# A change to a kernel

A Trainium2 kernel in Tile. Each change is traced through the code before it is run; then its result is given, and at the end why.

## The inputs

From the reference program:

~~~python
D_MODEL = 2048
BATCH = 1
SEQ = 512
DEPTH = 1
CHUNK = 64
D_MIX = D_MODEL
D_REC = D_MIX // 2
REC_BLOCKS = 8
REC_BLOCK_W = D_REC // REC_BLOCKS
CONV_W = 4
LRU_C = 8.0
D_ATT = D_MIX - D_REC
HEAD_DIM = 128
N_HEADS = D_ATT // HEAD_DIM
Q_BLOCK = 128
D_FF = -(-8 * D_MODEL // (3 * 256)) * 256
D_IN = 2 * D_REC + 3 * D_ATT + N_HEADS
EPS = 1e-6
kernel_name = "hymba_rglru_fox_adaln_block"
_drawn_inputs = setup_inputs
def setup_inputs(seed: int = 0) -> dict:
    key = jax.random.key(seed)
    ks = jax.random.split(key, 24)
    f32 = jnp.float32
    nrm = lambda k, shape, s: jax.random.normal(k, shape, f32) * s
    a0 = jax.random.uniform(ks[10], (DEPTH, D_REC), f32, 0.9, 0.999)
    return {
        'x': jax.random.normal(ks[0], (BATCH, SEQ, D_MODEL), f32),
        'c': jax.random.normal(ks[1], (BATCH, D_MODEL), f32),
        'w_ada': nrm(ks[2], (DEPTH, D_MODEL, 6 * D_MODEL), 0.5 * D_MODEL ** -0.5),
        'b_ada': nrm(ks[3], (DEPTH, 6 * D_MODEL), 0.02),
        'g_mix': 1.0 + nrm(ks[4], (DEPTH, D_MODEL), 0.02),
        'w_in': nrm(ks[5], (DEPTH, D_MODEL, D_IN), D_MODEL ** -0.5),
        'conv_w': nrm(ks[6], (DEPTH, CONV_W, D_REC), CONV_W ** -0.5),
        'conv_b': nrm(ks[7], (DEPTH, D_REC), 0.02),
        'w_gate_a': nrm(ks[8], (DEPTH, REC_BLOCKS, REC_BLOCK_W, REC_BLOCK_W), REC_BLOCK_W ** -0.5),
        'b_gate_a': nrm(ks[9], (DEPTH, D_REC), 0.02),
        'w_gate_x': nrm(ks[11], (DEPTH, REC_BLOCKS, REC_BLOCK_W, REC_BLOCK_W), REC_BLOCK_W ** -0.5),
        'b_gate_x': nrm(ks[12], (DEPTH, D_REC), 0.02),
        'lru_logit': jnp.log(a0) - jnp.log1p(-a0),
        'b_forget': 2.0 + nrm(ks[13], (DEPTH, N_HEADS), 0.5),
        'g_q': 1.0 + nrm(ks[14], (DEPTH, HEAD_DIM), 0.02),
        'g_k': 1.0 + nrm(ks[15], (DEPTH, HEAD_DIM), 0.02),
        'g_out_rec': 1.0 + nrm(ks[16], (DEPTH, D_REC), 0.02),
        'g_out_att': 1.0 + nrm(ks[17], (DEPTH, D_ATT), 0.02),
        'w_out': nrm(ks[18], (DEPTH, D_MIX, D_MODEL), D_MIX ** -0.5),
        'g_ffn': 1.0 + nrm(ks[19], (DEPTH, D_MODEL), 0.02),
        'w_up': nrm(ks[20], (DEPTH, D_MODEL, 2 * D_FF), D_MODEL ** -0.5),
        'w_down': nrm(ks[21], (DEPTH, D_FF, D_MODEL), D_FF ** -0.5),
    }
def setup_inputs(seed=0):
    import zlib
    import numpy as np
    out = dict(_drawn_inputs(seed))
    spreads = {}
    factors = {'g_mix': 8.0,
     'conv_b': 5.128,
     'b_gate_a': 25.655,
     'b_gate_x': 24.035,
     'g_q': 8.0,
     'g_k': 8.0,
     'g_out_rec': 25.243,
     'g_out_att': 24.831,
     'g_ffn': 8.0}
    for name, (base, spread) in spreads.items():
        noise = np.random.default_rng([zlib.crc32(name.encode()), seed]).standard_normal(out[name].shape)
        drawn = base * np.exp(spread * noise) if base else spread * noise
        out[name] = __import__('jax').numpy.asarray(drawn.astype(out[name].dtype))
    for name, factor in factors.items():
        out[name] = (out[name] * factor).astype(out[name].dtype)
    return out
~~~

## The kernel

This version passes the check below.

~~~python
from contextlib import ExitStack
import concourse.bass as bass
import concourse.tile as tile
from concourse import mybir
from concourse.masks import make_identity
from concourse._compat import with_exitstack
F32 = mybir.dt.float32
F32R = mybir.dt.float32r
AF = mybir.ActivationFunctionType
ALU = mybir.AluOpType
AX = mybir.AxisListType
P = 128
D = 2048
S = 512
KT = D // P
NT = S // P
D_REC = 1024
NB = 8
NH = 8
DFF = 5632
FT = DFF // P
EPS = 1e-6
LRU_C = 8.0
GELU_C = 0.044715
GELU_S = 0.7978845608028654
HEAD_DIM = 128
NEG = -1.0e30
SH1, SC1, GT1, SH2, SC2, GT2 = range(6)
V_BADA, V_GMIX, V_GFFN = 0, 96, 112
V_CW, V_CB, V_BA, V_BX, V_LAM, V_GREC, V_GATT, V_GQ, V_GK = 128, 160, 168, 176, 184, 192, 200, 208, 209
NVEC = 210
AHEAD = 2000
RAW = 2
LATE = -400
ADA_LATE = -300
SPILL_LATE = -900
POOL_ADA = (GT1, SC2, SH2)
PARTS = [8, 8, 8, 8, 8, 4]
def R(ap):
    return ap.bitcast(F32R)
@with_exitstack
def block_kernel(ctx, tc, xT, crow, adaT, vecs, bfr, w1, wyr, wqkv0, wqkv, wgate, wout, wup, wdown, outT):
    nc = tc.nc
    PSUM = bass.MemoryType.PSUM
    cp = ctx.enter_context(tc.tile_pool(name="cp", bufs=1))
    wp = ctx.enter_context(tc.tile_pool(name="wp", bufs=3))
    ap_ = ctx.enter_context(tc.tile_pool(name="ap", bufs=2))
    pgp = ctx.enter_context(tc.tile_pool(name="pgp", bufs=1))
    sp = ctx.enter_context(tc.tile_pool(name="sp", bufs=4))
    psa = ctx.enter_context(tc.tile_pool(name="psa", bufs=4, space=PSUM))
    psm = ctx.enter_context(tc.tile_pool(name="psm", bufs=4, space=PSUM))
    drp = ctx.enter_context(tc.tile_pool(name="drp", bufs=1, space=bass.MemoryType.DRAM))
    TAGS = {"h": 32, "b": 16, "c": 16, "d": 4}
    def page(name, tag, shape=None):
        return pgp.tile(shape or [P, S], F32, tag=tag, name=name, bufs=TAGS[tag])
    def acc(name):
        return psa.tile([P, S], F32, tag="acc", name=name)
    def misc(name):
        return psm.tile([P, S], F32, tag="misc", name=name, bufs=3)
    def rgp(name):
        return psm.tile([P, S], F32, tag="rg", name=name, bufs=1)
    def small(w, name, bufs=4):
        return sp.tile([P, w], F32, tag=f"s{w}_{bufs}", name=name, bufs=bufs)
    c_b = cp.tile([P, D], F32, name="c_b")
    for hf in range(2):
        cs = slice(hf * 1024, (hf + 1) * 1024)
        nc.sync.dma_start(out=c_b[:, cs], in_=crow[:, cs].broadcast_to([P, 1024]))
        nc.scalar.activation(c_b[:, cs], c_b[:, cs], AF.Silu)
    vec = cp.tile([P, NVEC], F32, name="vec")
    nc.sync.dma_start(out=vec, in_=vecs)
    ident = cp.tile([P, P], F32, name="ident")
    make_identity(nc, ident)
    ones = cp.tile([P, P], F32, name="ones")
    nc.gpsimd.memset(ones, 1.0)
    mhalf = cp.tile([P, 8], F32, name="mhalf")
    nc.gpsimd.memset(mhalf, -0.5)
    dmask = cp.tile([P, P], F32, name="dmask")
    nc.gpsimd.memset(dmask, 0.0)
    nc.gpsimd.affine_select(out=dmask, in_=dmask, pattern=[[-1, P]], compare_op=ALU.is_ge,
                            fill=NEG, base=0, channel_multiplier=1)
    triu = cp.tile([P, P], F32, name="triu")
    nc.gpsimd.affine_select(out=triu, in_=ones, pattern=[[1, P]], compare_op=ALU.is_ge,
                            fill=0.0, base=0, channel_multiplier=-1)
    bfb = cp.tile([P, NH], F32, name="bfb")
    nc.sync.dma_start(out=bfb, in_=bfr.broadcast_to([P, NH]))
    def vcol(base, i=0):
        return vec[:, base + i:base + i + 1]
    ada_acc = [cp.tile([P, 2, KT], F32, name=f"ada_acc{j}") for j in range(6)]
    mods = [cp.tile([P, KT], F32, name=f"mod{j}") for j in range(6)]
    def ada_block(j, i):
        for hf in range(2):
            t = ap_.tile([P, 1024], F32, tag="ada", name=f"ada{j}_{i}_{hf}")
            nc.sync.dma_start(out=t, in_=adaT[j * KT + i, :, hf * 1024:(hf + 1) * 1024])
            cs = c_b[:, hf * 1024:(hf + 1) * 1024]
            ac = ada_acc[j][:, hf, i:i + 1]
            if j in POOL_ADA and i % 3 == 2:
                nc.gpsimd.tensor_mul(t, t, cs)
                nc.scalar.activation(t, t, AF.Copy, accum_out=ac)
            else:
                nc.vector.scalar_tensor_tensor(out=t, in0=t, scalar=1.0, in1=cs, op0=ALU.mult, op1=ALU.mult, accum_out=ac)
    def ada_fast(j, i):
        for hf in range(2):
            cs = slice(hf * 1024, (hf + 1) * 1024)
            if hf:
                t = pgp.tile([P, 1024], F32, tag="qk", name=f"adf{j}_{i}", bufs=2)
            else:
                t = ap_.tile([P, 1024], F32, tag="ada", name=f"ada{j}_{i}")
            nc.sync.dma_start(out=t, in_=adaT[j * KT + i, :, cs])
            nc.vector.scalar_tensor_tensor(out=t, in0=t, scalar=1.0, in1=c_b[:, cs],
                                           op0=ALU.mult, op1=ALU.mult, accum_out=ada_acc[j][:, hf, i:i + 1])
    def ada_fin(j):
        nc.vector.tensor_add(mods[j], ada_acc[j][:, 0, :], ada_acc[j][:, 1, :])
        nc.vector.tensor_add(mods[j], mods[j], vec[:, V_BADA + j * KT:V_BADA + (j + 1) * KT])
    pending = []
    def ada_some(n):
        with tc.high_priority(offset=ADA_LATE):
            for _ in range(n):
                if pending:
                    pending.pop(0)()
    def queue_ada(j, fin=None):
        for i in range(KT):
            pending.append(lambda j=j, i=i: ada_block(j, i))
        last = pending.pop()
        def tail():
            last()
            ada_fin(j)
            if fin:
                fin()
        pending.append(tail)
    def split_to(src, name, tag):
        hi, lo = page(name + "h", tag), page(name + "l", tag)
        nc.scalar.activation(R(hi), src, AF.Copy)
        nc.vector.tensor_sub(R(lo), src, hi)
        return hi, lo
    def wsplit(raw_ap, n, name, eng=None):
        hi = wp.tile([P, 1024], F32, tag="whi", name=name + "h")
        lo = wp.tile([P, 1024], F32, tag="wlo", name=name + "l")
        nc.scalar.activation(R(hi[:, :n]), raw_ap, AF.Copy)
        (eng or nc.vector).tensor_sub(R(lo[:, :n]), raw_ap, hi[:, :n])
        return hi, lo
    def mm(ps, l, r, start, stop):
        nc.tensor.matmul(ps, lhsT=R(l), rhs=R(r), start=start, stop=stop)
    def stream(src, kts, width, name, pool_lo=False, raw_hook=None):
        for q in range(len(kts) // 4):
            with tc.high_priority(offset=AHEAD):
                raw = wp.tile([P, 2048], F32, tag="raw", name=f"{name}r{q}", bufs=RAW)
                nc.sync.dma_start(out=raw[:, :4 * width], in_=src[kts[q * 4] // 4])
            if raw_hook:
                raw_hook(q, raw)
            for hf in range(2):
                with tc.high_priority(offset=AHEAD):
                    hi, lo = wsplit(raw[:, hf * 2 * width:(hf + 1) * 2 * width], 2 * width, f"{name}{q}_{hf}",
                                    nc.gpsimd if pool_lo and hf else None)
                for k2 in range(2):
                    yield kts[q * 4 + hf * 2 + k2], hi[:, k2 * width:(k2 + 1) * width], lo[:, k2 * width:(k2 + 1) * width]
    def fm_group(src, kts, act, name, width=512, ps=None, hooks=None, **kw):
        nf = width // P
        if ps is None:
            ps = [acc(f"{name}p{f}") for f in range(nf)]
        for n, (kt, hi, lo) in enumerate(stream(src, kts, width, name, **kw)):
            ah, al = act[kt]
            for f in range(nf):
                fs = slice(f * P, (f + 1) * P)
                st, en = n == 0, n == len(kts) - 1
                mm(ps[f], hi[:, fs], ah, st, False)
                mm(ps[f], hi[:, fs], al, False, False)
                mm(ps[f], lo[:, fs], ah, False, en)
            for fn in hooks.get(n, ()) if hooks else ():
                fn()
        return ps
    def tm_group(src, act, name, width, hooks=None, **kw):
        ps = [acc(f"{name}p{t}") for t in range(NT)]
        for n, (kt, hi, lo) in enumerate(stream(src, list(range(KT)), width, name, **kw)):
            ah, al = act[kt]
            for t in range(NT):
                ts = slice(t * P, (t + 1) * P)
                st, en = n == 0, n == KT - 1
                mm(ps[t][:, :width], ah[:, ts], hi, st, False)
                mm(ps[t][:, :width], ah[:, ts], lo, False, False)
                mm(ps[t][:, :width], al[:, ts], hi, False, en)
            for fn in hooks.get(n, ()) if hooks else ():
                fn()
        return ps
    def rms_rstd(ssum, out, n):
        nc.gpsimd.tensor_scalar(out=out, in0=ssum, scalar1=1.0 / n, scalar2=EPS, op0=ALU.mult, op1=ALU.add)
        nc.gpsimd.tensor_tensor(out, out, mhalf[:, :out.shape[-1]], ALU.pow)
    def rstd_bcast(ssq, n, name):
        ps = rgp(name + "a")
        for t in range(NT):
            nc.tensor.matmul(ps[:, t:t + 1], lhsT=ssq[:, t * P:(t + 1) * P], rhs=ones[:, 0:1], start=True, stop=True)
        tok = small(NT, name + "t")
        nc.vector.tensor_copy(out=tok, in_=ps[:, :NT])
        rms_rstd(tok, tok, n)
        pb = rgp(name + "b")
        for t in range(NT):
            nc.tensor.matmul(pb[:, t * P:(t + 1) * P], lhsT=tok[:, t:t + 1].broadcast_to([P, P]), rhs=ident,
                             start=True, stop=True)
        out = cp.tile([P, S], F32, name=name, tag="rstd_b", bufs=2)
        nc.scalar.activation(out, pb, AF.Copy)
        return out
    def square_acc(ssq, src, first, name, tag):
        if first:
            nc.scalar.activation(ssq, src, AF.Square)
        else:
            sq = page(name, tag)
            nc.scalar.activation(sq, src, AF.Square)
            nc.gpsimd.tensor_add(ssq, ssq, sq)
    def log1p_exp(dst, z, w, name):
        e = small(w, name + "e", 2)
        s = small(w, name + "s", 2)
        q = small(w, name + "q", 2)
        nc.scalar.activation(e, z, AF.Abs)
        nc.scalar.activation(e, e, AF.Exp, scale=-1.0)
        nc.vector.tensor_scalar_add(s, e, 2.0)
        nc.vector.reciprocal(s, s)
        nc.vector.tensor_mul(s, s, e)
        nc.vector.tensor_mul(q, s, s)
        nc.vector.tensor_scalar(out=dst, in0=q, scalar1=2.0 / 15.0, scalar2=2.0 / 13.0, op0=ALU.mult, op1=ALU.add)
        for k in (11, 9, 7, 5, 3, 1):
            nc.vector.tensor_mul(dst, dst, q)
            nc.vector.tensor_scalar_add(dst, dst, 2.0 / k)
        nc.vector.tensor_mul(dst, dst, s)
    ssq_x = cp.tile([P, S], F32, name="ssq_x", tag="ssq", bufs=2)
    bg = cp.tile([P, KT], F32, name="bg")
    nc.vector.tensor_scalar_add(bg, vec[:, V_BADA + SC1 * KT:V_BADA + (SC1 + 1) * KT], 1.0)
    def load_x(kt, name):
        t = ap_.tile([P, S], F32, tag="x", name=f"{name}{kt}", bufs=2)
        nc.sync.dma_start(out=t, in_=xT[kt])
        return t
    A = []
    hp = []
    xs = []
    w1ps = [acc(f"w1p{f}") for f in range(4)] + [misc(f"w1p{f}") for f in range(4, 7)] + [rgp("w1p7")]
    for kt in range(KT):
        ada_fast(SC1, kt)
        xt = page(f"x{kt}", "b")
        nc.sync.dma_start(out=xt, in_=xT[kt])
        xs.append(xt)
        raws = [page(f"w1r{kt}_{i}", "d") for i in range(2)]
        for i in range(2):
            nc.sync.dma_start(out=raws[i], in_=w1[kt][:, i * 512:(i + 1) * 512])
        a = cp.tile([P, 1], F32, name=f"A{kt}")
        nc.vector.scalar_tensor_tensor(out=a, in0=ada_acc[SC1][:, 0, kt:kt + 1], scalar=ada_acc[SC1][:, 1, kt:kt + 1],
                                       in1=bg[:, kt:kt + 1], op0=ALU.add, op1=ALU.add)
        nc.vector.tensor_mul(a, a, vcol(V_GMIX, kt))
        A.append(a)
        h, l = page(f"hph{kt}", "h"), page(f"hpl{kt}", "h")
        nc.scalar.activation(R(h), xt, AF.Copy, scale=a)
        nc.vector.scalar_tensor_tensor(out=R(l), in0=xt, scalar=a, in1=h, op0=ALU.mult, op1=ALU.subtract)
        hp.append((h, l))
        wh = wp.tile([P, 1024], F32, tag="whi", name=f"w1h{kt}")
        wl = wp.tile([P, 1024], F32, tag="wlo", name=f"w1l{kt}")
        for i in range(2):
            cs = slice(i * 512, (i + 1) * 512)
            nc.scalar.activation(R(wh[:, cs]), raws[i], AF.Copy)
            nc.vector.tensor_sub(R(wl[:, cs]), raws[i], wh[:, cs])
        square_acc(ssq_x, xt, kt == 0, f"sqx{kt}", "c")
        for f in range(8):
            fs = slice(f * P, (f + 1) * P)
            mm(w1ps[f], wh[:, fs], h, kt == 0, False)
            mm(w1ps[f], wh[:, fs], l, False, False)
            mm(w1ps[f], wl[:, fs], h, False, kt == KT - 1)
    xr = []
    for f in range(8):
        t = page(f"xr{f}", "c")
        if f % 2:
            nc.vector.tensor_copy(out=t, in_=w1ps[f])
        else:
            nc.scalar.activation(t, w1ps[f], AF.Copy)
        xd = drp.tile([P, S], F32, name=f"xrd{f}")
        with tc.high_priority(offset=SPILL_LATE):
            nc.sync.dma_start(out=xd, in_=t)
        xr.append(xd)
    rstd_x = rstd_bcast(ssq_x, D, "rstd_x")
    hs_ = []
    sh1 = []
    def make_h(kt):
        s1 = cp.tile([P, 1], F32, name=f"sh1_{kt}")
        nc.vector.scalar_tensor_tensor(out=s1, in0=ada_acc[SH1][:, 0, kt:kt + 1], scalar=ada_acc[SH1][:, 1, kt:kt + 1],
                                       in1=vcol(V_BADA + SH1 * KT, kt), op0=ALU.add, op1=ALU.add)
        sh1.append(s1)
        t = xs[kt]
        nc.scalar.activation(t, t, AF.Copy, scale=A[kt])
        nc.gpsimd.tensor_mul(t, t, rstd_x)
        h, l = page(f"hh{kt}", "h"), page(f"hl{kt}", "h")
        nc.scalar.activation(R(h), t, AF.Identity, bias=s1)
        nc.vector.scalar_tensor_tensor(out=R(l), in0=t, scalar=s1, in1=h, op0=ALU.add, op1=ALU.subtract)
        hs_.append((h, l))
    def sh1_block(kt):
        ada_fast(SH1, kt)
        make_h(kt)
    hk0 = {}
    for kt in range(10):
        hk0.setdefault(kt * 8 // 5, []).append(lambda kt=kt: sh1_block(kt))
    yr0 = fm_group(wyr[0], list(range(KT)), hp, "yr0", hooks=hk0)
    yr = []
    for f in range(4):
        t = page(f"yr{f}", "c")
        nc.vector.tensor_mul(t, yr0[f], rstd_x)
        yd = drp.tile([P, S], F32, name=f"yrd{f}")
        with tc.high_priority(offset=SPILL_LATE):
            nc.sync.dma_start(out=yd, in_=t)
        yr.append(yd)
    queue_ada(GT1)
    queue_ada(SC2)
    queue_ada(SH2)
    queue_ada(GT2)
    def add(hooks, n, *fns):
        hooks.setdefault(n, []).extend(fns)
        return hooks
    def ada1():
        ada_some(1)
    cum = cp.tile([P, NT, NH], F32, name="cum")
    cum_d = drp.tile([NT * NH, P], F32, name="cum_d")
    y_att = [None] * NH
    ssq_att = None
    def forget(ps):
        z = cp.tile([P, NT * NH], F32, name="z")
        z3 = z.rearrange("p (t h) -> p t h", t=NT)
        for t in range(NT):
            nc.vector.tensor_add(z3[:, t, :], ps[t][:, 384:392], bfb)
        def rest():
            lf = cp.tile([P, NT * NH], F32, name="lf")
            log1p_exp(lf, z, NT * NH, "lf")
            nc.vector.scalar_tensor_tensor(out=lf, in0=z, scalar=0.0, in1=lf, op0=ALU.min, op1=ALU.subtract)
            pc = rgp("pc")
            nc.tensor.matmul(pc[:, 0:32], lhsT=triu, rhs=lf, start=True, stop=True)
            nc.tensor.matmul(pc[:, 32:64], lhsT=ones, rhs=lf, start=True, stop=True)
            tot = cp.tile([P, 2, 32], F32, name="tot")
            nc.vector.tensor_copy(out=tot.rearrange("p a b -> p (a b)"), in_=pc[:, 0:64])
            cumf = cum.rearrange("p t h -> p (t h)")
            nc.vector.tensor_copy(out=cumf[:, 0:8], in_=tot[:, 0, 0:8])
            run = tot[:, 1, 0:8]
            for t in range(1, NT):
                nc.vector.tensor_add(cumf[:, t * 8:(t + 1) * 8], tot[:, 0, t * 8:(t + 1) * 8], run)
                if t < NT - 1:
                    nc.vector.tensor_add(tot[:, 1, t * 8:(t + 1) * 8], tot[:, 1, t * 8:(t + 1) * 8], run)
                    run = tot[:, 1, t * 8:(t + 1) * 8]
            pt = rgp("pt")
            nc.tensor.transpose(out=pt[:32, :P], in_=cumf, identity=ident)
            ct = cp.tile([P, P], F32, name="ct")
            nc.vector.tensor_copy(out=ct[:32, :], in_=pt[:32, :P])
            nc.sync.dma_start(out=cum_d, in_=ct[:32, :])
        return rest
    cum_v = cum_d.rearrange("(t h) p -> h t p", h=NH)
    gqs = cp.tile([P, 1], F32, name="gqs")
    nc.vector.tensor_scalar_mul(gqs, vcol(V_GQ), HEAD_DIM ** -0.5)
    def head_evac(h, ps):
        qk = pgp.tile([P, NT, 2 * P], F32, tag="qk", name=f"qk{h}", bufs=2)
        vh = page(f"vh{h}", "d", [P, NT, P])
        vl = page(f"vl{h}", "d", [P, NT, P])
        for t in range(NT):
            if t % 2:
                nc.vector.tensor_copy(out=qk[:, t, :], in_=ps[t][:, 0:256])
            else:
                nc.scalar.activation(qk[:, t, :], ps[t][:, 0:256], AF.Copy)
            nc.scalar.activation(R(vh[:, t, :]), ps[t][:, 256:384], AF.Copy)
            nc.vector.tensor_sub(R(vl[:, t, :]), ps[t][:, 256:384], vh[:, t, :])
        return qk[:, :, 0:P], qk[:, :, P:2 * P], vh, vl
    def attention(h, q, k, vh, vl):
        st = {}
        def stats():
            ss = small(8, f"ss{h}")
            for a, z in ((0, q), (1, k)):
                sq = page(f"sq{h}_{a}", "b", [P, NT, P])
                nc.scalar.activation(sq, z, AF.Square)
                nc.vector.tensor_reduce(out=ss[:, 4 * a:4 * a + 4], in_=sq, axis=AX.X, op=ALU.add)
            rms_rstd(ss, ss, HEAD_DIM)
            for a, z in ((0, q), (1, k)):
                nc.vector.tensor_tensor(out=z, in0=z, in1=ss[:, 4 * a:4 * a + 4].unsqueeze(2).broadcast_to([P, NT, P]), op=ALU.mult)
        def qk_t():
            qkT = []
            for a, z, g in ((0, q, gqs), (1, k, vcol(V_GK))):
                pt = misc(f"qkt{h}_{a}")
                for t in range(NT):
                    nc.tensor.transpose(out=pt[:, t * P:(t + 1) * P], in_=z[:, t, :], identity=ident)
                hi, lo = page(f"qkh{h}_{a}", "b"), page(f"qkl{h}_{a}", "b")
                nc.scalar.activation(R(hi), pt, AF.Copy, scale=g)
                nc.vector.scalar_tensor_tensor(out=R(lo), in0=pt, scalar=g, in1=hi, op0=ALU.mult, op1=ALU.subtract)
                qkT.append((hi, lo))
            st["qk"] = qkT
            cb = ap_.tile([P, NT, P], F32, tag="cb", name=f"cb{h}", bufs=1)
            nc.sync.dma_start(out=cb, in_=cum_v[h:h + 1].broadcast_to([P, NT, P]))
            cbf = cb.rearrange("p t d -> p (t d)")
            st["p"] = []
            for b in range(NT):
                n = (b + 1) * P
                bs = slice(b * P, n)
                bt = page(f"bt{h}_{b}", "b")
                nc.scalar.activation(bt[:, :n], cbf[:, :n], AF.Identity, scale=-1.0, bias=cum[:, b, h:h + 1])
                nc.gpsimd.tensor_add(bt[:, bs], bt[:, bs], dmask)
                st["p"].append(bt)
        def score(b):
            (qh, ql), (kh, kl) = st["qk"]
            n = (b + 1) * P
            bs = slice(b * P, n)
            ps = misc(f"s{h}_{b}")
            mm(ps[:, :n], qh[:, bs], kh[:, :n], True, False)
            mm(ps[:, :n], qh[:, bs], kl[:, :n], False, False)
            mm(ps[:, :n], ql[:, bs], kh[:, :n], False, True)
            p = st["p"][b]
            nm, sm = small(1, f"nm{h}_{b}"), small(1, f"sm{h}_{b}")
            nc.vector.tensor_tensor_reduce(out=p[:, :n], in0=ps[:, :n], in1=p[:, :n], scale=-1.0, scalar=3.0e38,
                                           op0=ALU.add, op1=ALU.min, accum_out=nm)
            nc.scalar.activation(p[:, :n], p[:, :n], AF.Exp, scale=-1.0, bias=nm, accum_out=sm)
            nc.vector.reciprocal(sm, sm)
            nc.vector.tensor_scalar_mul(p[:, :n], p[:, :n], sm)
        def pt_(kb):
            pt = misc(f"pt{h}_{kb}")
            ks = slice(kb * P, (kb + 1) * P)
            for b in range(kb, NT):
                nc.tensor.transpose(out=pt[:, b * P:(b + 1) * P], in_=st["p"][b][:, ks], identity=ident)
            qs = slice(kb * P, S)
            hi, lo = page(f"pth{h}_{kb}", "b"), page(f"ptl{h}_{kb}", "b")
            nc.scalar.activation(R(hi[:, qs]), pt[:, qs], AF.Copy)
            nc.vector.tensor_sub(R(lo[:, qs]), pt[:, qs], hi[:, qs])
            st[kb] = (hi, lo)
        def pv(kb):
            if kb == 0:
                st["po"] = misc(f"po{h}")
            po = st["po"]
            hi, lo = st[kb]
            qs = slice(kb * P, S)
            mm(po[:, qs], vh[:, kb, :], hi[:, qs], kb == 0, False)
            mm(po[:, qs], vh[:, kb, :], lo[:, qs], False, False)
            mm(po[:, qs], vl[:, kb, :], hi[:, qs], False, kb == NT - 1)
            if kb == NT - 1:
                y = page(f"ya{h}", "b")
                nc.scalar.activation(y, po, AF.Copy)
                square_acc(ssq_att, y, h == 0, f"sqa{h}", "b")
                y_att[h] = drp.tile([P, S], F32, name=f"yad{h}")
                nc.sync.dma_start(out=y_att[h], in_=y)
        L = lambda f, *a: (lambda: f(*a))
        return [L(stats), L(qk_t), L(score, 0), L(score, 1), L(score, 2), L(score, 3),
                L(pt_, 0), L(pt_, 1), L(pv, 0), L(pt_, 2), L(pv, 1), L(pt_, 3), L(pv, 2), L(pv, 3)]
    spn = cp.tile([P, NB], F32, name="spn")
    zl = cp.tile([P, NB], F32, name="zl")
    hs = [None] * NB
    def gelu2(y, name, tag):
        w = page(name, tag)
        nc.gpsimd.tensor_mul(w, y, y)
        nc.vector.scalar_tensor_tensor(out=w, in0=w, scalar=1.0 / GELU_C, in1=y, op0=ALU.add, op1=ALU.mult)
        nc.scalar.activation(w, w, AF.Tanh, scale=GELU_C * GELU_S)
        nc.vector.scalar_tensor_tensor(out=w, in0=w, scalar=1.0, in1=y, op0=ALU.add, op1=ALU.mult)
        return w
    nc.vector.tensor_scalar_mul(zl, vec[:, V_LAM:V_LAM + NB], -1.0)
    def make_spn():
        log1p_exp(spn, zl, NB, "spn")
        nc.vector.scalar_tensor_tensor(out=spn, in0=zl, scalar=0.0, in1=spn, op0=ALU.max, op1=ALU.add)
        nc.vector.tensor_scalar_mul(spn, spn, -LRU_C)
    bin_ = cp.tile([P, 12], F32, name="bin")
    ba = []
    def bias_in(kt):
        if kt == 0:
            ba.extend(page(f"ba{j}", "c") for j in range(3))
        for j, sd in enumerate((w1[kt][:, :512], w1[kt][:, 512:],
                                wyr[0][kt // 4][:, (kt % 4) * 512:(kt % 4 + 1) * 512])):
            src = ap_.tile([P, S], F32, tag="x", name=f"bw{kt}_{j}", bufs=2)
            nc.sync.dma_start(out=src, in_=sd)
            s1 = sh1[kt]
            if kt == 0:
                nc.vector.tensor_scalar_mul(ba[j], src, s1)
            else:
                nc.vector.scalar_tensor_tensor(out=ba[j], in0=src, scalar=s1, in1=ba[j], op0=ALU.mult, op1=ALU.add)
    def bias_sum():
        ps = rgp("binp")
        for f in range(12):
            nc.tensor.matmul(ps[:, f:f + 1], lhsT=ba[f // 4][:, (f % 4) * P:(f % 4 + 1) * P], rhs=ones[:, 0:1],
                             start=True, stop=True)
        nc.vector.tensor_copy(out=bin_, in_=ps[:, :12])
    def rec_pair(ns):
        X, U, UH, UL, GP, RG, IG = {}, {}, {}, {}, {}, {}, {}
        def conv(n):
            x = page(f"xrl{n}", "c")
            nc.sync.dma_start(out=x, in_=xr[n])
            X[n] = x
            nc.gpsimd.tensor_mul(x, x, rstd_x)
            nc.scalar.activation(x, x, AF.Identity, bias=bin_[:, n:n + 1])
            u = page(f"u{n}", "c")
            nc.scalar.activation(u, x, AF.Identity, scale=vcol(V_CW, n * 4 + 3), bias=vcol(V_CB, n))
            for j in (1, 2, 3):
                nc.vector.scalar_tensor_tensor(out=u[:, j:], in0=x[:, :S - j], scalar=vcol(V_CW, n * 4 + 3 - j),
                                               in1=u[:, j:], op0=ALU.mult, op1=ALU.add)
            U[n] = u
            UH[n], UL[n] = split_to(u, f"u{n}", "c")
            gw = page(f"gw{n}", "c", [P, 256])
            nc.sync.dma_start(out=gw, in_=wgate[n])
            gpg = page(f"gpg{n}", "c")
            gh, gl = gpg[:, 0:256], gpg[:, 256:512]
            nc.scalar.activation(R(gh), gw, AF.Copy)
            nc.gpsimd.tensor_sub(R(gl), gw, gh)
            GP[n] = (gh, gl)
        def gate(n, a):
            gh, gl = GP[n]
            ps = rgp(f"gp{n}_{a}")
            cs = slice(a * P, (a + 1) * P)
            mm(ps, gh[:, cs], UH[n], True, False)
            mm(ps, gh[:, cs], UL[n], False, False)
            mm(ps, gl[:, cs], UH[n], False, True)
            g = page(f"g{n}_{a}", "c")
            nc.scalar.activation(g, ps, AF.Identity, bias=vcol(V_BA + a * NB, n))
            (RG, IG)[a][n] = g
        def gates():
            for n in ns:
                nc.scalar.activation(RG[n], RG[n], AF.Sigmoid)
            for n in ns:
                nc.scalar.activation(IG[n], IG[n], AF.Sigmoid)
            for n in ns:
                nc.scalar.activation(X[n], RG[n], AF.Tanh, scale=spn[:, n:n + 1])
            for n in ns:
                nc.scalar.activation(RG[n], RG[n], AF.Exp, scale=spn[:, n:n + 1])
            for n in ns:
                nc.gpsimd.tensor_mul(IG[n], IG[n], U[n])
            for n in ns:
                nc.vector.tensor_mul(U[n], RG[n], RG[n])
                nc.vector.scalar_tensor_tensor(out=X[n], in0=U[n], scalar=1.0, in1=X[n], op0=ALU.add, op1=ALU.mult)
        def scan():
            for n in ns:
                nc.scalar.activation(X[n], X[n], AF.Sqrt, scale=-1.0)
            for n in ns:
                nc.gpsimd.tensor_mul(IG[n], IG[n], X[n])
            for n in ns:
                nc.vector.tensor_tensor_scan(out=U[n], data0=RG[n], data1=IG[n], initial=0.0, op0=ALU.mult, op1=ALU.add)
                hs[n] = U[n]
        def finish():
            for n in ns:
                if n < 4:
                    yl = page(f"yrl{n}", "c")
                    nc.sync.dma_start(out=yl, in_=yr[n])
                    nc.scalar.activation(yl, yl, AF.Identity, bias=bin_[:, 8 + n:9 + n])
                    rec_out(n, gelu2(yl, f"ge{n}", "c"))
                else:
                    hs[n] = drp.tile([P, S], F32, name=f"hsd{n}")
                    nc.sync.dma_start(out=hs[n], in_=U[n])
        L = lambda f, *a: (lambda: f(*a))
        n0, n1 = ns
        return [L(conv, n0), L(conv, n1), L(gate, n0, 0), L(gate, n0, 1), L(gate, n1, 0), L(gate, n1, 1), L(gates), L(scan), L(finish)]
    ssq_att = cp.tile([P, S], F32, name="ssq_att", tag="ssq", bufs=2)
    ssq_rec = cp.tile([P, S], F32, name="ssq_rec", tag="ssq", bufs=2)
    def rec_out(n, g):
        y = hs[n]
        if n >= 4:
            y = page(f"hsl{n}", "c")
            nc.sync.dma_start(out=y, in_=hs[n])
        nc.vector.scalar_tensor_tensor(out=y, in0=g, scalar=0.5, in1=y, op0=ALU.mult, op1=ALU.mult)
        square_acc(ssq_rec, y, n == 0, f"sqr{n}", "c")
        if n < 4:
            hs[n] = drp.tile([P, S], F32, name=f"yrecd{n}")
            nc.sync.dma_start(out=hs[n], in_=y)
        else:
            hs[n] = y
    ATT_STEPS = (None, 4, 6, 6, 7, 7, 10, 11, 12, 12, 13, 13, 14, 15)
    LAST_STEPS = (None, 3, 5, 5, 6, 6, 8, 9, 10, 10, 11, 11, 12, 13)
    REC_STEPS = (6, 8, 12, 13, 14, 15)
    carry = []
    hk0 = {}
    for i in range(6):
        add(hk0, i * 2, lambda i=i: sh1_block(10 + i))
    ps = tm_group(wqkv0, hs_, "h0", 392, hooks=hk0)
    frest = None
    for h in range(NH):
        ev = head_evac(h, ps)
        if h == 0:
            frest = forget(ps)
            make_spn()
        att = attention(h, *ev)
        att[0]()
        hk = {}
        for n, f in zip((1, 3, 5), carry):
            add(hk, n, f)
        carry = []
        if h == 0:
            add(hk, 2, frest)
        for n, f in zip((ATT_STEPS if h < NH - 1 else LAST_STEPS)[1:], att[1:]):
            add(hk, n, f)
        if h < 2:
            for kt in range(8):
                add(hk, kt * 2, lambda kt=kt + 8 * h: bias_in(kt))
        if h == 2:
            add(hk, 1, bias_sum)
        if 3 <= h < 7:
            rp = rec_pair((2 * h - 6, 2 * h - 5))
            for n, f in zip(REC_STEPS, rp):
                add(hk, n, f)
            carry = rp[len(REC_STEPS):]
        if h >= 2:
            add(hk, 5, ada1)
            add(hk, 13, ada1)
        if h < NH - 1:
            ps = tm_group(wqkv[h], hs_, f"h{h + 1}", 384, hooks=hk)
    add(hk, 2, ada1)
    add(hk, 8, ada1)
    add(hk, 14, lambda: st_att.append(rstd_bcast(ssq_att, D - D_REC, "rstd_att")))
    st_att = []
    yr1 = fm_group(wyr[1], list(range(KT)), hs_, "yr1", hooks=hk)
    gy = []
    for f in range(4):
        g = page(f"gy{f}", "c")
        nc.scalar.activation(g, yr1[f], AF.Copy)
        gy.append(gelu2(g, f"ge{4 + f}", "c"))
    rstd_att = st_att[0]
    mix = [None] * KT
    def make_mix(kt, y, gbase, i, rb, tag):
        nc.vector.scalar_tensor_tensor(out=y, in0=y, scalar=vcol(gbase, i), in1=rb, op0=ALU.mult, op1=ALU.mult)
        mix[kt] = split_to(y, f"mx{kt}", tag)
    def reload(src, name):
        t = ap_.tile([P, S], F32, tag="x", name=name, bufs=2)
        nc.sync.dma_start(out=t, in_=src)
        return t
    for i in range(NH):
        make_mix(8 + i, reload(y_att[i], f"yal{i}"), V_GATT, i, rstd_att, "b")
    for f in range(4):
        rec_out(4 + f, gy[f])
    def mix_rec():
        rstd_rec = rstd_bcast(ssq_rec, D_REC, "rstd_rec")
        for i in range(NB):
            make_mix(i, reload(hs[i], f"hsr{i}") if i < 4 else hs[i], V_GREC, i, rstd_rec, "h")
    korder = list(range(8, 16)) + list(range(8))
    a2 = cp.tile([P, KT], F32, name="a2")
    hr = []
    a2_done = []
    def with_a2():
        if not a2_done:
            while len(pending) > KT:
                ada_some(1)
            nc.vector.scalar_tensor_tensor(out=a2, in0=mods[SC2], scalar=1.0, in1=vec[:, V_GFFN:V_GFFN + KT], op0=ALU.add, op1=ALU.mult)
            a2_done.append(1)
    def make_hr(kt):
        h, l = page(f"hrh{kt}", "h"), page(f"hrl{kt}", "h")
        s = a2[:, kt:kt + 1]
        nc.scalar.activation(R(h), x1[kt], AF.Copy, scale=s)
        nc.vector.scalar_tensor_tensor(out=R(l), in0=x1[kt], scalar=s, in1=h, op0=ALU.mult, op1=ALU.subtract)
        hr.append((h, l))
    ssq_1 = cp.tile([P, S], F32, name="ssq_1", tag="ssq", bufs=2)
    x1 = [None] * KT
    for g in range(4):
        hk = {}
        for n in range(8):
            add(hk, 2 * n + 1, ada1)
        if g == 0:
            add(hk, 4, mix_rec)
        ps = fm_group(wout[g], korder, mix, f"wo{g}", hooks=hk)
        for f in range(4):
            kt = g * 4 + f
            xt = load_x(kt, "x3_")
            t = page(f"x1_{kt}", "c")
            nc.vector.scalar_tensor_tensor(out=t, in0=ps[f], scalar=mods[GT1][:, kt:kt + 1], in1=xt, op0=ALU.mult, op1=ALU.add)
            square_acc(ssq_1, t, kt == 0, f"sq1_{kt}", "d")
            x1[kt] = t
            if g == 3:
                with_a2()
            if g == 3 and f == 0:
                for k2 in range(12):
                    make_hr(k2)
            if g == 3:
                make_hr(kt)
    h2 = []
    r1 = []
    def make_h2(kt):
        t = page(f"h2x{kt}", "d")
        nc.scalar.activation(t, x1[kt], AF.Copy, scale=a2[:, kt:kt + 1])
        nc.gpsimd.tensor_mul(t, t, r1[0])
        s2 = mods[SH2][:, kt:kt + 1]
        h, l = page(f"h2h{kt}", "h"), page(f"h2l{kt}", "h")
        nc.scalar.activation(R(h), t, AF.Identity, bias=s2)
        nc.vector.scalar_tensor_tensor(out=R(l), in0=t, scalar=s2, in1=h, op0=ALU.add, op1=ALU.subtract)
        h2.append((h, l))
    bu_acc = cp.tile([P, S], F32, name="bu_acc", tag="rstd_b", bufs=2)
    bup = cp.tile([P, 4], F32, name="bup")
    def up_bias(q, raw):
        for k in range(4):
            kt = q * 4 + k
            src = raw[:, k * 512:(k + 1) * 512]
            s2 = mods[SH2][:, kt:kt + 1]
            if kt == 0:
                nc.vector.tensor_scalar_mul(bu_acc, src, s2)
            else:
                nc.vector.scalar_tensor_tensor(out=bu_acc, in0=src, scalar=s2, in1=bu_acc, op0=ALU.mult, op1=ALU.add)
    def bank(i, f, name):
        return acc(name) if i % 2 == 0 else (misc(name) if f < 3 else rgp(name))
    f0 = 0
    gi = 0
    for pi, part in enumerate(PARTS):
        act = []
        for g in range(part // 2):
            hk = {}
            if gi < 4:
                for n in (3, 7, 11, 15):
                    add(hk, n, ada1)
            if gi == 0:
                add(hk, 3, lambda: r1.append(rstd_bcast(ssq_1, D, "rstd_1")))
                for kt in range(KT):
                    add(hk, max(kt, 4), lambda kt=kt: make_h2(kt))
            ps = fm_group(wup[gi], list(range(KT)), hr if gi == 0 else h2, f"up{gi}", hooks=hk,
                          raw_hook=up_bias if gi == 0 else None,
                          ps=[bank(gi, f, f"up{gi}p{f}") for f in range(4)])
            if gi == 0:
                pb = misc("bup_p")
                for f in range(4):
                    nc.tensor.matmul(pb[:, f:f + 1], lhsT=bu_acc[:, f * P:(f + 1) * P], rhs=ones[:, 0:1], start=True, stop=True)
                nc.vector.tensor_copy(out=bup, in_=pb[:, :4])
            for f in range(2):
                t = page(f"sg{gi}_{f}", "d")
                if gi == 0:
                    nc.vector.tensor_mul(t, ps[f], r1[0])
                    nc.scalar.activation(t, t, AF.Silu, bias=bup[:, f:f + 1])
                    t2 = page(f"su{gi}_{f}", "d")
                    nc.vector.tensor_mul(t2, ps[2 + f], r1[0])
                    nc.vector.scalar_tensor_tensor(out=t, in0=t2, scalar=bup[:, 2 + f:3 + f], in1=t, op0=ALU.add, op1=ALU.mult)
                else:
                    nc.scalar.activation(t, ps[f], AF.Silu)
                    nc.vector.tensor_mul(t, ps[2 + f], t)
                act.append(split_to(t, f"ac{gi}_{f}", "b"))
            gi += 1
        last = pi == len(PARTS) - 1
        assert not pending
        for g in range(4):
            src = wdown[g, f0 // 4:(f0 + part) // 4]
            ps = fm_group(src, list(range(part)), act, f"dn{pi}_{g}",
                          ps=[bank(gi + g, f, f"dn{pi}_{g}p{f}") for f in range(4)])
            for f in range(4):
                kt = g * 4 + f
                nc.vector.scalar_tensor_tensor(out=x1[kt], in0=ps[f], scalar=mods[GT2][:, kt:kt + 1], in1=x1[kt],
                                               op0=ALU.mult, op1=ALU.add)
                if last:
                    nc.sync.dma_start(out=outT[kt], in_=x1[kt])
        f0 += part
def _pieces(w):
    import numpy as np
    k, n = w.shape
    return np.ascontiguousarray(w.reshape(k // 512, 4, 128, n).transpose(0, 2, 1, 3)).reshape(k // 512, 128, 4 * n)
def kernel(**inputs):
    import numpy as np
    import concourse.bacc as _bacc
    from concourse.bass_utils import run_bass_kernel_spmd as _run
    g = {k: np.asarray(v) for k, v in inputs.items()}
    col = lambda v: v.reshape(-1, 128).T
    w_in = g["w_in"][0]
    w_out, w_up, w_down = g["w_out"][0], g["w_up"][0], g["w_down"][0]
    hcol = lambda h: [w_in[:, o + h * 128:o + (h + 1) * 128] for o in (2048, 3072, 4096)]
    arrays = {
        "xT": g["x"][0].T.reshape(16, 128, 512),
        "crow": g["c"].reshape(1, 2048),
        "adaT": g["w_ada"][0].T.reshape(96, 128, 2048),
        "vecs": np.concatenate([
            col(g["b_ada"][0]), col(g["g_mix"][0]), col(g["g_ffn"][0]),
            g["conv_w"][0].reshape(4, 8, 128).transpose(2, 1, 0).reshape(128, 32),
            col(g["conv_b"][0]), col(g["b_gate_a"][0]), col(g["b_gate_x"][0]), col(g["lru_logit"][0]),
            col(g["g_out_rec"][0]), col(g["g_out_att"][0]), col(g["g_q"][0]), col(g["g_k"][0])], axis=1),
        "bfr": g["b_forget"].reshape(1, 8),
        "w1": w_in[:, :1024].reshape(16, 128, 1024),
        "wyr": np.stack([_pieces(w_in[:, 1024 + i * 512:1536 + i * 512]) for i in range(2)]),
        "wqkv0": _pieces(np.concatenate(hcol(0) + [w_in[:, 5120:5128]], axis=1)),
        "wqkv": np.stack([_pieces(np.concatenate(hcol(h), axis=1)) for h in range(1, 8)]),
        "wgate": np.concatenate([g["w_gate_a"][0], g["w_gate_x"][0]], axis=2),
        "wout": np.stack([_pieces(w_out[:, i * 512:(i + 1) * 512]) for i in range(4)]),
        "wup": np.stack([_pieces(np.concatenate([w_up[:, i * 256:(i + 1) * 256],
                                                 w_up[:, 5632 + i * 256:5632 + (i + 1) * 256]], axis=1)) for i in range(22)]),
        "wdown": np.stack([_pieces(w_down[:, i * 512:(i + 1) * 512]) for i in range(4)]),
    }
    nc = _bacc.Bacc("TRN2", target_bir_lowering=False, num_devices=1, dynamic_dma_scratch_size=1024)
    ins, args = {}, []
    for name, a in arrays.items():
        a = np.ascontiguousarray(a)
        ins["in_" + name] = a
        args.append(nc.dram_tensor("in_" + name, a.shape, mybir.dt.from_np(a.dtype), kind="ExternalInput").ap())
    args.append(nc.dram_tensor("out_T", (16, 128, 512), F32, kind="ExternalOutput").ap())
    with tile.TileContext(nc) as tc:
        block_kernel(tc, *args)
    r = _run(nc, [ins], core_ids=[0])
    o = r.results[0]["out_T"]
    return np.ascontiguousarray(o.reshape(2048, 512).T).reshape(1, 512, 2048)
~~~

## The check

Each version is built for the chip and then run in the instruction-level simulator with its race detector on. The run must end, and the outputs must be finite and agree with the reference within bounds. A version can fail by a data race, a semaphore race, a deadlock, NaN or inf, wrong values, a read of memory that it has not written, or a refusal by the build. The simulator fills memory that was never written with NaN and refuses most reads of bytes that still belong to an earlier tile. Tile gives a tile its slot at its first write; tiles of one tag take their slots in the order in which the code first writes them, while other ready work may be reordered; a deadlock over slots is found when the kernel is built.

## Change 1, to the kernel above

~~~diff
--- before.py
+++ after.py
@@ -31,7 +31,9 @@
 NVEC = 210
 AHEAD = 2000
 RAW = 2
-LATE = -400
+EVAC = 2500
+MIX_STEPS = (12, 13, 14, 15)
+MIXREC = 6
 ADA_LATE = -300
 SPILL_LATE = -900
 POOL_ADA = (GT1, SC2, SH2)
@@ -62,16 +64,22 @@
     def small(w, name, bufs=4):
         return sp.tile([P, w], F32, tag=f"s{w}_{bufs}", name=name, bufs=bufs)
     c_b = cp.tile([P, D], F32, name="c_b")
-    for hf in range(2):
-        cs = slice(hf * 1024, (hf + 1) * 1024)
-        nc.sync.dma_start(out=c_b[:, cs], in_=crow[:, cs].broadcast_to([P, 1024]))
-        nc.scalar.activation(c_b[:, cs], c_b[:, cs], AF.Silu)
     vec = cp.tile([P, NVEC], F32, name="vec")
-    nc.sync.dma_start(out=vec, in_=vecs)
+    with tc.high_priority(offset=100000):
+        cr = pgp.tile([P, D // 2], F32, tag="qk", name="cr0", bufs=2), pgp.tile([P, D // 2], F32, tag="qk", name="cr1", bufs=2)
+        for hf in range(2):
+            nc.sync.dma_start(out=cr[hf][:1, :], in_=crow[:, hf * 1024:(hf + 1) * 1024])
+        one = cp.tile([P, P], F32, name="ones")
+        nc.vector.memset(one, 1.0)
+        for q in range(4):
+            cs = slice(q * 512, (q + 1) * 512)
+            pc = acc(f"cps{q}")
+            nc.tensor.matmul(pc, lhsT=one[:1, :], rhs=cr[q // 2][:1, (q % 2) * 512:(q % 2 + 1) * 512], start=True, stop=True)
+            nc.scalar.activation(c_b[:, cs], pc, AF.Silu)
+        nc.sync.dma_start(out=vec, in_=vecs)
     ident = cp.tile([P, P], F32, name="ident")
     make_identity(nc, ident)
-    ones = cp.tile([P, P], F32, name="ones")
-    nc.gpsimd.memset(ones, 1.0)
+    ones = one
     mhalf = cp.tile([P, 8], F32, name="mhalf")
     nc.gpsimd.memset(mhalf, -0.5)
     dmask = cp.tile([P, P], F32, name="dmask")
@@ -181,16 +189,22 @@
             for fn in hooks.get(n, ()) if hooks else ():
                 fn()
         return ps
-    def rms_rstd(ssum, out, n):
+    def rms_rstd(ssum, out, n, inv=None):
         nc.gpsimd.tensor_scalar(out=out, in0=ssum, scalar1=1.0 / n, scalar2=EPS, op0=ALU.mult, op1=ALU.add)
+        if inv is not None:
+            nc.gpsimd.tensor_copy(out=inv, in_=out)
         nc.gpsimd.tensor_tensor(out, out, mhalf[:, :out.shape[-1]], ALU.pow)
-    def rstd_bcast(ssq, n, name):
+        if inv is not None:
+            nc.gpsimd.tensor_mul(inv, inv, out)
+    def rstd_bcast(ssq, n, name, inv=None, times=None):
         ps = rgp(name + "a")
         for t in range(NT):
             nc.tensor.matmul(ps[:, t:t + 1], lhsT=ssq[:, t * P:(t + 1) * P], rhs=ones[:, 0:1], start=True, stop=True)
         tok = small(NT, name + "t")
         nc.vector.tensor_copy(out=tok, in_=ps[:, :NT])
-        rms_rstd(tok, tok, n)
+        rms_rstd(tok, tok, n, inv)
+        if times is not None:
+            nc.gpsimd.tensor_mul(tok, tok, times)
         pb = rgp(name + "b")
         for t in range(NT):
             nc.tensor.matmul(pb[:, t * P:(t + 1) * P], lhsT=tok[:, t:t + 1].broadcast_to([P, P]), rhs=ident,
@@ -231,7 +245,7 @@
     hp = []
     xs = []
     w1ps = [acc(f"w1p{f}") for f in range(4)] + [misc(f"w1p{f}") for f in range(4, 7)] + [rgp("w1p7")]
-    for kt in range(KT):
+    def w1_loads(kt):
         ada_fast(SC1, kt)
         xt = page(f"x{kt}", "b")
         nc.sync.dma_start(out=xt, in_=xT[kt])
@@ -239,6 +253,13 @@
         raws = [page(f"w1r{kt}_{i}", "d") for i in range(2)]
         for i in range(2):
             nc.sync.dma_start(out=raws[i], in_=w1[kt][:, i * 512:(i + 1) * 512])
+        return xt, raws
+    for kt in range(KT):
+        if kt < 2:
+            with tc.high_priority(offset=90000):
+                xt, raws = w1_loads(kt)
+        else:
+            xt, raws = w1_loads(kt)
         a = cp.tile([P, 1], F32, name=f"A{kt}")
         nc.vector.scalar_tensor_tensor(out=a, in0=ada_acc[SC1][:, 0, kt:kt + 1], scalar=ada_acc[SC1][:, 1, kt:kt + 1],
                                        in1=bg[:, kt:kt + 1], op0=ALU.add, op1=ALU.add)
@@ -425,11 +446,17 @@
             mm(po[:, qs], vh[:, kb, :], lo[:, qs], False, False)
             mm(po[:, qs], vl[:, kb, :], hi[:, qs], False, kb == NT - 1)
             if kb == NT - 1:
-                y = page(f"ya{h}", "b")
+                if h == NH - 1:
+                    y = pgp.tile([P, 1024], F32, tag="qk", name=f"ya{h}", bufs=2)[:, :S]
+                else:
+                    y = page(f"ya{h}", "b")
                 nc.scalar.activation(y, po, AF.Copy)
                 square_acc(ssq_att, y, h == 0, f"sqa{h}", "b")
-                y_att[h] = drp.tile([P, S], F32, name=f"yad{h}")
-                nc.sync.dma_start(out=y_att[h], in_=y)
+                if h == NH - 1:
+                    y_att[h] = y
+                else:
+                    y_att[h] = drp.tile([P, S], F32, name=f"yad{h}")
+                    nc.sync.dma_start(out=y_att[h], in_=y)
         L = lambda f, *a: (lambda: f(*a))
         return [L(stats), L(qk_t), L(score, 0), L(score, 1), L(score, 2), L(score, 3),
                 L(pt_, 0), L(pt_, 1), L(pv, 0), L(pt_, 2), L(pv, 1), L(pt_, 3), L(pv, 2), L(pv, 3)]
@@ -559,7 +586,8 @@
     ps = tm_group(wqkv0, hs_, "h0", 392, hooks=hk0)
     frest = None
     for h in range(NH):
-        ev = head_evac(h, ps)
+        with tc.high_priority(offset=EVAC):
+            ev = head_evac(h, ps)
         if h == 0:
             frest = forget(ps)
             make_spn()
@@ -590,31 +618,46 @@
             ps = tm_group(wqkv[h], hs_, f"h{h + 1}", 384, hooks=hk)
     add(hk, 2, ada1)
     add(hk, 8, ada1)
-    add(hk, 14, lambda: st_att.append(rstd_bcast(ssq_att, D - D_REC, "rstd_att")))
-    st_att = []
-    yr1 = fm_group(wyr[1], list(range(KT)), hs_, "yr1", hooks=hk)
-    gy = []
-    for f in range(4):
-        g = page(f"gy{f}", "c")
-        nc.scalar.activation(g, yr1[f], AF.Copy)
-        gy.append(gelu2(g, f"ge{4 + f}", "c"))
-    rstd_att = st_att[0]
+    att_rms = cp.tile([P, NT], F32, name="att_rms")
     mix = [None] * KT
-    def make_mix(kt, y, gbase, i, rb, tag):
-        nc.vector.scalar_tensor_tensor(out=y, in0=y, scalar=vcol(gbase, i), in1=rb, op0=ALU.mult, op1=ALU.mult)
-        mix[kt] = split_to(y, f"mx{kt}", tag)
     def reload(src, name):
         t = ap_.tile([P, S], F32, tag="x", name=name, bufs=2)
         nc.sync.dma_start(out=t, in_=src)
         return t
-    for i in range(NH):
-        make_mix(8 + i, reload(y_att[i], f"yal{i}"), V_GATT, i, rstd_att, "b")
+    def mix_att(i):
+        y = reload(y_att[i], f"yal{i}") if i < NH - 1 else y_att[i]
+        h, l = page(f"mx{8 + i}h", "b"), page(f"mx{8 + i}l", "b")
+        g = vcol(V_GATT, i)
+        nc.scalar.activation(R(h), y, AF.Copy, scale=g)
+        nc.vector.scalar_tensor_tensor(out=R(l), in0=y, scalar=g, in1=h, op0=ALU.mult, op1=ALU.subtract)
+        mix[8 + i] = (h, l)
+    for i in range(4):
+        add(hk, MIX_STEPS[i], lambda i=i: mix_att(i))
+    yr1 = fm_group(wyr[1], list(range(KT)), hs_, "yr1", hooks=hk)
+    for i in range(4, NH):
+        mix_att(i)
+    gy = []
+    for f in range(4):
+        g, w = page(f"gy{f}", "c"), page(f"ge{4 + f}", "c")
+        nc.scalar.activation(w, yr1[f], AF.Square)
+        nc.vector.tensor_copy(out=g, in_=yr1[f])
+        nc.vector.scalar_tensor_tensor(out=w, in0=w, scalar=1.0 / GELU_C, in1=g, op0=ALU.add, op1=ALU.mult)
+        nc.scalar.activation(w, w, AF.Tanh, scale=GELU_C * GELU_S)
+        nc.vector.scalar_tensor_tensor(out=w, in0=w, scalar=1.0, in1=g, op0=ALU.add, op1=ALU.mult)
+        gy.append(w)
     for f in range(4):
         rec_out(4 + f, gy[f])
+    st_att = []
+    def rstd_a():
+        st_att.append(rstd_bcast(ssq_att, D - D_REC, "rstd_att", inv=att_rms))
     def mix_rec():
-        rstd_rec = rstd_bcast(ssq_rec, D_REC, "rstd_rec")
+        ratio = rstd_bcast(ssq_rec, D_REC, "ratio", times=att_rms)
         for i in range(NB):
-            make_mix(i, reload(hs[i], f"hsr{i}") if i < 4 else hs[i], V_GREC, i, rstd_rec, "h")
+            y = reload(hs[i], f"hsr{i}") if i < 4 else hs[i]
+            nc.vector.scalar_tensor_tensor(out=y, in0=y, scalar=vcol(V_GREC, i), in1=ratio, op0=ALU.mult, op1=ALU.mult)
+            mix[i] = split_to(y, f"mx{i}", "h")
+    def bank(i, f, name):
+        return acc(name) if i % 2 == 0 else (misc(name) if f < 3 else rgp(name))
     korder = list(range(8, 16)) + list(range(8))
     a2 = cp.tile([P, KT], F32, name="a2")
     hr = []
@@ -638,13 +681,16 @@
         for n in range(8):
             add(hk, 2 * n + 1, ada1)
         if g == 0:
-            add(hk, 4, mix_rec)
-        ps = fm_group(wout[g], korder, mix, f"wo{g}", hooks=hk)
+            add(hk, 2, rstd_a)
+            add(hk, MIXREC, mix_rec)
+        ps = fm_group(wout[g], korder, mix, f"wo{g}", hooks=hk, ps=[bank(g, f, f"wo{g}p{f}") for f in range(4)])
         for f in range(4):
             kt = g * 4 + f
             xt = load_x(kt, "x3_")
             t = page(f"x1_{kt}", "c")
-            nc.vector.scalar_tensor_tensor(out=t, in0=ps[f], scalar=mods[GT1][:, kt:kt + 1], in1=xt, op0=ALU.mult, op1=ALU.add)
+            nc.scalar.activation(t, ps[f], AF.Copy, scale=mods[GT1][:, kt:kt + 1])
+            nc.vector.tensor_mul(t, t, st_att[0])
+            nc.gpsimd.tensor_add(t, t, xt)
             square_acc(ssq_1, t, kt == 0, f"sq1_{kt}", "d")
             x1[kt] = t
             if g == 3:
@@ -676,8 +722,6 @@
                 nc.vector.tensor_scalar_mul(bu_acc, src, s2)
             else:
                 nc.vector.scalar_tensor_tensor(out=bu_acc, in0=src, scalar=s2, in1=bu_acc, op0=ALU.mult, op1=ALU.add)
-    def bank(i, f, name):
-        return acc(name) if i % 2 == 0 else (misc(name) if f < 3 else rgp(name))
     f0 = 0
     gi = 0
     for pi, part in enumerate(PARTS):
~~~

### Trace

1. Hunks in order.
- Constants: `LATE` goes; `EVAC`, `MIX_STEPS`, `MIXREC` come.
- Prologue: `cr0`/`cr1` (tag "qk"), four `cps` banks (tag "acc"), `c_b`, `vec`, `one`.
- `rms_rstd` and `rstd_bcast`: `inv` and `times`, on [P, 4] tiles.
- `w1_loads`: high priority for kt 0 and 1 (tags "ada", "qk", "b", "d").
- `pv`: `ya7` moves from "b" to "qk" and is not spilled.
- `head_evac`: priority 2500.
- Output mix: `att_rms`, `mix_att` in hooks 12–15 of yr1, inline gelu, `rstd_a`, `ratio`.
- wout: hooks 2 and 6, `bank(g, ...)`, a three-instruction evacuation.

2. Constants. Is `LATE` still read? The printed code uses only `ADA_LATE` and `SPILL_LATE`. `bank` now stands above the wout loop and is still in scope for up and down. `make_mix` has no caller left. `gelu2` is still defined for `finish`.

3. Prologue data. `cr[hf][:1, :]` receives 1024 floats in partition 0. The matmul reads `cr[q // 2][:1, (q % 2) * 512 ...]`: q=0 takes cr0 0..511, q=1 takes cr0 512..1023, q=3 takes cr1 512..1023. Are the unwritten partitions 1..127 read? No, both operands stop at `:1`. With K=1, `lhsT=one[:1, :]` is [1,128] and rhs is [1,512]; the output is [128,512] fp32, 2048 B, exactly one bank. `start=True` overwrites. ACT reads it into `c_b[:, cs]`, so all 2048 columns are written over four trips. `one` is memset before the matmul; the Trainium skill allows both operands from SBUF and the output in PSUM.

4. Prologue slots. "acc" has 4: cps0..3, then w1p0..3 wait for the Silu reads, which depend only on the prologue. "qk" has 2 of 4096 B: cr0, cr1, then adf of kt 0 and kt 1, which follow the matmuls' reads. For the two high-priority trips: "ada" needs 2 of 2, "d" 4 of 4, "b" 2 of 16. kt 2 needs the "d" pages of kt 0, freed by `tensor_sub(R(wl...))`, which needs `wh` and the raws and nothing from kt 2. No cycle. `vec` is loaded before `bg` reads it.

5. `rms_rstd` with `inv`. For v = ssum/n + EPS: inv = v, out = v^-0.5, inv = v·v^-0.5 = sqrt(v). `tok` is copied into `att_rms` before the in-place pow; these are Pool instructions on SBUF, and Tile records the dependencies among them. The lanes also stay the same, so no Q7 core reads another core's partitions. `mhalf[:, :4]` fits.

6. Algebra. Attention operands are y·g with no rstd. Recurrent operands are y·g·ratio, ratio = rstd_rec·sqrt(v_att). After wout, the sum times `st_att[0]` = v_att^-0.5 gives both halves their proper normalisation. The layout is feature on partitions and token on the free axis, and `rstd_att` is [P,S] by token, so the product is right. The GT1 scale is per partition and commutes; x is added last. `att_rms` is written in hook 2 and read in hook 6.

7. `ya7`. "qk" order ends qk6, qk7, ya7. Does ya7 wait on something later? It takes qk6's slot, and head 6's last read of q and k was its `qk_t`, long finished; qk7 is likewise read only by `stats` and `qk_t`. `mix_att(7)` reads it after yr1, and nothing takes "qk" afterwards. `[:, :S]` is fully written by the Copy. Only i<7 goes through `reload`.

8. "b" pages, 16. In yr1 the `LAST_STEPS` put pv(2) at 12 and pv(3) at 13, appended before the mix hooks. Live after hook 12: pth3, ptl3 and mix 8's two. Hook 13 adds sqa7 and mix 9. The final mix needs all 16: pth3/ptl3 go free at pv(3), and sqa7 after the Pool add into `ssq_att`. Both come earlier in code and need no mix page. y_att[0..3] were stored in heads 0..3, and DRAM tiles are tracked.

9. Inline gelu. `w` = y² by ACT from PSUM, `g` = y by DVE from the same bank. Two engines reading one bank at once would collide, by the Trainium skill's page on PSUM. Both accesses are on one tile under Tile, which serialises a same-bank pair of engines. Then (w + 1/c)·g, tanh with scale c·s, (w+1)·g equals the old formula; `rec_out` applies 0.5. "c" holds four g, four w, then hsl and sqr pages: g goes free after its last multiply, and w after `rec_out`. Demand stays under 16 with the carry finished at hook 5.

10. Statistics buffers. "rstd_b" (2): rstd_x, rstd_att, ratio, bu_acc, rstd_1. ratio needs rstd_x released; its last readers are `conv` and yr0. rstd_att now lives until the wout g=3 evacuation, which precedes up gi=0. So bu_acc and rstd_1 both find slots whether they are reused in rotation or by first free. "ssq": ssq_1 needs ssq_att's slot at worst, read in hook 2 of g=0, while ssq_1 is first written after g=0.

11. PSUM in wout. g=0 takes acc; hooks 2 and 6 use "rg" in turn. g=1 takes misc×3 and rg, with no rg user in its hooks. g=2 takes acc, g=3 misc and rg. Then up gi=0 takes acc, its hook 3 uses rg and `bup_p` one misc, all after the g=3 evacuation in code. Evacuation of g needs `st_att[0]`, made in g=0. Each mix list entry: mix[8..15] exist before wout, mix[0..7] after hook 6, and n=8 is the first use.

12. Evacuation. ACT Copy with a [P,1] scale from PSUM, DVE multiply of SBUF tiles, Pool add of SBUF tiles: Pool sees no PSUM. `mods[GT1]` needs 16 pending blocks: 14 run before wout (two for each of heads 2..7, plus 2) and 8 in g=0, so it is complete.

13. `EVAC`. The offset reorders ready work only; `head_evac` depends on finished sums and on slots freed by earlier heads' pv steps. `forget`, at normal priority, still reads acc before head 1's matmuls overwrite it.

14. Space, in bytes per partition, padded to 32. cp 23,040 with `att_rms`'s 32; wp 16,384+24,576=40,960; ap 8,192+4,096+2,048=14,336; pgp 65,536+32,768+32,768+8,192+8,192=147,456; sp 704. Total 226,496. 229,376 less a 1,024 scratch is 228,352, so at most 1,856 remain.

15. Weighing. No fault was met. The riskiest new access is the long-lived `rstd_att` with ratio, bu_acc and rstd_1 in two slots; it closes because its last reader, `nc.vector.tensor_mul(t, t, st_att[0])`, stands before the up phase. The forecast is that the version passes; the residual risk is the scheduler under the new priorities.

Verdict before the run: it passes the check (chance of passing: 87 in 100).

### Result

The version passed the check.

## Why change 1 passed

A near version deadlocked:

~~~text
DeadlockException: Deadlock detected!
Tile mx15l_5556 (needed by I-5558, InstTensorScalarPtr from kernel.py::629) is waiting for a slot of tag 'b' of pool 'pgp' (bufs=16); all of that tag's slots are held by mx10h_5515, mx10l_5516, mx11h_5533, mx11l_5534, mx12h_5539, mx12l_5540, mx13h_5545, mx13l_5546, mx14h_5551, mx14l_5552, mx15h_5555, mx8h_5461, mx8l_5462, mx9h_5493, mx9l_5494, ya7_5480.
Tile wo03_0h_5918 (needed by I-5920, InstActivation from kernel.py::146) is waiting for a slot of tag 'whi' of pool 'wp' (bufs=3); all of that tag's slots are held by wo01_1h_5745, wo02_0h_5846, wo02_1h_5882.
[cut]
~~~

From that version to this one:

~~~diff
--- before.py
+++ after.py
@@ -447,5 +447,8 @@
             mm(po[:, qs], vl[:, kb, :], hi[:, qs], False, kb == NT - 1)
             if kb == NT - 1:
-                y = page(f"ya{h}", "b")
+                if h == NH - 1:
+                    y = pgp.tile([P, 1024], F32, tag="qk", name=f"ya{h}", bufs=2)[:, :S]
+                else:
+                    y = page(f"ya{h}", "b")
                 nc.scalar.activation(y, po, AF.Copy)
                 square_acc(ssq_att, y, h == 0, f"sqa{h}", "b")
~~~

The tightest place is tag "b", with 16 slots. `mix_att` gives each of 8 heads an `h` and an `l` page there, and `fm_group` for wout reads all 16, so none is free until wout. Head 7's output is not spilled: `y_att[h] = y` keeps it in SBUF until `mix_att(7)` reads it.

The near version took `y = page(f"ya{h}", "b")` for head 7 too. That makes 17 pages for 16 slots. Its message lists the holders: seven pairs mx8 to mx14, `mx15h_5555` and `ya7_5480`. The waiting tile `mx15l_5556` is the output of I-5558, the `scalar_tensor_tensor` whose `in0=y` is ya7. The instruction that would be the last reader of ya7 therefore waits for a slot, and the other fifteen pages wait for wout. The whi line is likely backlog behind this.

Here `tag="qk"` puts ya7 in a slot of the right size. qk6 and qk7 are last read by their heads' `qk_t`, and no later tile uses "qk". The earlier kernel was protected by spilling every head and splitting a reloaded "x" tile. The deciding rule comes from the message and the code: a tile needs a free slot of its tag at its first write.

The trace in hindsight. The forecast was right. Steps 7 and 8 decided it together: ya7 sits in "qk", and "The final mix needs all 16". The trace did not add the two into the 17 that a "b" page for ya7 would give, and step 15 named `rstd_att` as the riskiest access instead.

Step 10 is false in "its last readers are `conv` and yr0": after yr0, `make_h` still reads `rstd_x` for kt 10 to 15, and `conv` in head 6's hooks comes last. The slot conclusion stands.

The byte sum in step 14 recounts to 226,496 with at most 1,856 left. The pass settles the open doubt about the scheduler under the new priorities for this build only.

To carry over. When a spilled tile is instead kept on chip until a later step reads it, count it together with every page of its tag that is still live when that step's last output is first written.
